# A change to a kernel

A Trainium2 kernel in raw Bass. Each change is traced through the code before it is run; then its result is given, and at the end why.

## The inputs

From the reference program:

~~~python
D_MODEL = 1024
BATCH = 1
SEQ = 512
DEPTH = 1
GRID_W = 64
CTX_LEN = 256
RET_HEADS = 4
RET_DK = D_MODEL // RET_HEADS
RET_DV = 2 * D_MODEL // RET_HEADS
RET_CHUNK = 128
DIFF_DH = 64
DIFF_HEADS = D_MODEL // (2 * DIFF_DH)
DIFF_DV = 2 * DIFF_DH
Q_BLOCK = 128
N_EXPERTS = 32
TOP_K = 4
D_FF = D_MODEL
SWIGLU_LIMIT = 7.0
SWIGLU_ALPHA = 1.702
MOE_BLOCK = 128
ROPE_BASE = 10000.0
EPS = 1e-6
RET_QK_W = RET_HEADS * RET_DK
RET_V_W = RET_HEADS * RET_DV
DIFF_QK_W = DIFF_HEADS * 2 * DIFF_DH
DIFF_V_W = DIFF_HEADS * DIFF_DV
IN_SPLITS = (RET_QK_W, RET_QK_W, RET_V_W, RET_V_W, DIFF_QK_W, DIFF_QK_W, DIFF_V_W, D_MODEL, D_MODEL)
IN_COLS = sum(IN_SPLITS)
kernel_name = "hybrid_retention_diffattn_moe_dit_block"
_drawn_inputs = setup_inputs
def setup_inputs(seed: int = 0) -> dict:
    key = jax.random.key(seed)
    ks = jax.random.split(key, 32)
    f32 = jnp.float32
    nrm = lambda k, shape, s: jax.random.normal(k, shape, f32) * s
    decay_base = jnp.asarray(np.log(2.0 ** (5 + np.arange(RET_HEADS)) - 1.0), f32)
    return {
        "x": nrm(ks[0], (BATCH, SEQ, D_MODEL), 1.0),
        "c": nrm(ks[1], (BATCH, D_MODEL), 1.0),
        "ctx": nrm(ks[2], (BATCH, CTX_LEN, D_MODEL), 1.0),
        "c_ctx": nrm(ks[3], (D_MODEL,), 1.0),
        "norm1_g": 1.0 + nrm(ks[4], (DEPTH, D_MODEL), 0.1),
        "norm2_g": 1.0 + nrm(ks[5], (DEPTH, D_MODEL), 0.1),
        "w_mod": nrm(ks[6], (DEPTH, D_MODEL, 6 * D_MODEL), 0.5 * D_MODEL ** -0.5),
        "b_mod": nrm(ks[7], (DEPTH, 6 * D_MODEL), 0.02),
        "w_in": nrm(ks[8], (DEPTH, D_MODEL, IN_COLS), D_MODEL ** -0.5),
        "ret_decay_logit": decay_base[None, None, :] + nrm(ks[9], (DEPTH, 2, RET_HEADS), 0.1),
        "ret_norm_g": 1.0 + nrm(ks[10], (DEPTH, RET_HEADS, RET_DV), 0.1),
        "diff_q_norm_g": 1.0 + nrm(ks[11], (DEPTH, DIFF_DH), 0.1),
        "diff_k_norm_g": 1.0 + nrm(ks[12], (DEPTH, DIFF_DH), 0.1),
        "diff_lambda": nrm(ks[13], (DEPTH, 4, DIFF_DH), 0.1),
        "diff_norm_g": 1.0 + nrm(ks[14], (DEPTH, DIFF_DV), 0.1),
        "w_br_ret": nrm(ks[15], (DEPTH, RET_V_W, D_MODEL), RET_V_W ** -0.5),
        "w_br_diff": nrm(ks[16], (DEPTH, DIFF_V_W, D_MODEL), DIFF_V_W ** -0.5),
        "w_out": nrm(ks[17], (DEPTH, D_MODEL, D_MODEL), D_MODEL ** -0.5),
        "router_w": nrm(ks[18], (DEPTH, D_MODEL, N_EXPERTS), D_MODEL ** -0.5),
        "router_b": nrm(ks[19], (DEPTH, N_EXPERTS), 0.01),
        "exp_w1": nrm(ks[20], (DEPTH, N_EXPERTS, D_MODEL, 2 * D_FF), D_MODEL ** -0.5),
        "exp_b1": nrm(ks[21], (DEPTH, N_EXPERTS, 2 * D_FF), 0.02),
        "exp_w2": nrm(ks[22], (DEPTH, N_EXPERTS, D_FF, D_MODEL), D_FF ** -0.5),
        "exp_b2": nrm(ks[23], (DEPTH, N_EXPERTS, D_MODEL), 0.02),
    }
def setup_inputs(seed=0):
    import zlib
    import numpy as np
    out = dict(_drawn_inputs(seed))
    spreads = {}
    factors = {'ret_norm_g': 3.147,
     'diff_q_norm_g': 5.822,
     'diff_k_norm_g': 6.012,
     'diff_lambda': 8.0,
     'diff_norm_g': 2.776,
     'router_b': 4.099,
     'exp_b1': 8.0,
     'exp_b2': 8.0}
    for name, (base, spread) in spreads.items():
        noise = np.random.default_rng([zlib.crc32(name.encode()), seed]).standard_normal(out[name].shape)
        drawn = base * np.exp(spread * noise) if base else spread * noise
        out[name] = __import__('jax').numpy.asarray(drawn.astype(out[name].dtype))
    for name, factor in factors.items():
        out[name] = (out[name] * factor).astype(out[name].dtype)
    return out
~~~

## The kernel

This version passes the check below. Parts that the changes do not touch are left out, as marked.

~~~python
from contextlib import ExitStack
import concourse.bass as bass
from concourse import mybir
F32 = mybir.dt.float32
F32R = mybir.dt.float32r
BF16 = mybir.dt.bfloat16
I32 = mybir.dt.int32
U32 = mybir.dt.uint32
ALU = mybir.AluOpType
ACT = mybir.ActivationFunctionType
AX = mybir.AxisListType
P = 128
D = 1024
KC = D // P
L = 512
LT = L // P
C = 256
CT = C // P
T = L + C
TT = T // P
COL = 512
KH = 4
NRAW = 4
NSPL = 2
ERAW = 6
ESPL = 4
RET_HEADS = 4
DK = D // RET_HEADS
DV = 2 * D // RET_HEADS
GRID_W = 64
GRID_H = L // GRID_W
DH = 64
HG = 4
GROUPS = 2
N_EXPERTS = 32
TOP_K = 4
LIMIT = 7.0
ALPHA = 1.702
EPS = 1e-6
LAMBDA_INIT = 0.2
MAX_BLOCKS = L * TOP_K // P - 1 + N_EXPERTS
OVER = MAX_BLOCKS - N_EXPERTS
ITEMS = MAX_BLOCKS + 1
RQ, RK, RV, RG, DQ, DKK, DVV, GA, GB = 0, 1024, 2048, 4096, 6144, 7168, 8192, 9216, 10240
MOD0, MOD_N = 0, 24
RET0, RET_N = 24, 8
# ... lines 47 to 51 left out
C_ID = 0
C_TRI = C_ID + P
C_WIN = C_TRI + P
WIN = 2 * L - P
C_ROPE_R = C_WIN + WIN
C_ROPE_D = C_ROPE_R + 2 * GRID_H + 2 * GRID_W
C_IOTA = C_ROPE_D + LT * 2 * DH
C_TOK = C_IOTA + N_EXPERTS
C_THR = C_TOK + LT
C_CODE = C_THR + 1
C_EXP = C_CODE + 1
C_EYE3 = C_EXP + 1
N_CONST = C_EYE3 + N_EXPERTS
A_WORDS = 17920
A_X, A_BMOD, A_SQ = 0, 6144, 12288
A_RAWQK = 0
A_QT, A_KT, A_V, A_GATE, A_DEC, A_TMP = 3072, 4096, 5632, 8704, 10752, 12288
A_ACC = A_WORDS - 4096
A_PROB = 0
A_AT = 3072
A_OY, A_DV, A_DQT, A_DKT = 4608, 5632, 8704, 10752
A_ACC2 = 0
A_XN = 4096
A_GFB, A_GAB, A_A2B, A_SH2B = 8192, 9216, 10240, 11264
A_H2T = 0
A_HT = 12288
A_BIAS = 14336
A_BSRC, A_BR = 10240, 1024
A_TX = 13824
A_GAP = 13312
A_RT = 15872
A_EW = 10240
A_XG, A_Y, A_GS, A_LS, A_TH, A_AC = 0, 1024, 2048, 2560, 3072, 9216
def at(i, per, k):
    return i * per + k
class Steps:
    def __init__(self, eng, sem, base=0):
        self.eng, self.sem, self.base, self.k = eng, sem, base, 0
    def did(self, ins):
        ins.then_inc(self.sem, 1)
        self.k += 1
    def wait(self):
        self.eng.wait_ge(self.sem, self.base + self.k)
def build(nc, a, scratch):
    mod_d, h2_d, list_d, acc_d, accr_d = scratch
    ctx = ExitStack()
    with ctx:
        def sb(name, shape, dt=F32):
            return ctx.enter_context(nc.sbuf_tensor(name, shape, dt))
        def sem(name):
            return ctx.enter_context(nc.semaphore(name))
        cst = sb("cst", [P, N_CONST])
        raw = sb("raw", [P, NRAW, KH, COL])
        whi = sb("whi", [P, NSPL, KH, COL], F32R)
        wlo = sb("wlo", [P, NSPL, KH, COL], F32R)
        hhi = sb("hhi", [P, KC, T], F32R)
# ... lines 108 to 110 left out
        ar = sb("ar", [P, A_WORDS])
        cc = sb("cc", [P, KC, 2])
        ct = sb("ct", [P, KC, 2])
        mcols = sb("mcols", [P, 5, KC])
        ones = sb("ones", [P, 16])
        ss = sb("ss", [P, 16])
        sm = sb("sm", [P, 16])
        rs = sb("rs", [P, 16])
# ... lines 119 to 123 left out
        lam = sb("lam", [P, 8])
        nmx = sb("nmx", [P, 2, 2])
        den = sb("den", [P, 2, 2])
        rd = sb("rd", [P, 2, 2])
        sel = sb("sel", [P, P], BF16)
        small = sb("small", [P, 32])
        def F(off, *shape):
            n = 1
            for s in shape:
                n *= s
            v = ar[:, off:off + n]
            if len(shape) == 1:
                return v
            names = "abc"[:len(shape)]
            return v.rearrange("p (%s) -> p %s" % (" ".join(names), " ".join(names)),
                               **{names[k]: shape[k] for k in range(len(shape) - 1)})
        ps = ctx.enter_context(nc.psum_tensor("ps", [P, 8, 512], F32))
# ... lines 141 to 148 left out
        mod_stored = sem("mod_stored")
        mod_cols = sem("mod_cols")
# ... lines 151 to 163 left out
        mod_rows = sem("mod_rows")
# ... lines 165 to 169 left out
        h_lo = sem("h_lo")
        mod_vec = sem("mod_vec")
        pre_done = sem("pre_done")
        r_head = sem("r_head")
        r_exp = sem("r_exp")
        r_arg = sem("r_arg")
        r_step = sem("r_step")
# ... lines 177 to 214 left out
        ov_done = sem("ov_done")
        ob_out = sem("ob_out")
        ob_sum = sem("ob_sum")
        ob_rstd = sem("ob_rstd")
        yd_done = sem("yd_done")
# ... lines 220 to 290 left out
        def R(*shape):
            n = 1
            for x in shape:
                n *= x
            rt[0] += n
            assert rt[0] <= A_WORDS
            return F(rt[0] - n, *shape)
# ... lines 298 to 314 left out
        def act_gate(act, hi, used, base, done):
            per = 0
            for cg in range(2):
                hi(base, per, 0, 2 * cg + 2)
                hi(base, per, 0, 2 * cg + 3)
                used(base, per, 0, 2 * cg + 1)
                for f in range(4):
                    c = 4 * cg + f
                    if c >= 2:
                        act.wait_ge(gg_out, done + c - 1)
                    act.activation(F(A_TMP if base == GA0 else A_OY, 2, 512)[:, c % 2, :], ps[:, c, :],
                                   ACT.Tanh, scale=0.5).then_inc(gg_tanh, 1)
        def bias_thirds(dve, tl, bias):
            V = nc.vector
# ... lines 329 to 346 left out
        def dve_gate(dve, lo, base, done):
            V = nc.vector
# ... lines 349 to 367 left out
        def _(sp):
            def load(src, base, per, i, j, cols=COL):
                m = base - RET0 + j - NRAW + 1
                if base == MOD0:
                    if j >= NRAW:
                        sp.wait_ge(mod_used, j - NRAW + 1)
                elif isinstance(i, int) and per * i + base - RET0 + j < NRAW:
                    sp.wait_ge(mod_used, MOD_N - NRAW + j + 1)
                else:
                    sp.wait_ge(hi_made, at(i, per, m))
                    sp.wait_ge(lo_made, at(i, per, m))
                dst = raw[:, j % NRAW, :, :]
                if cols != COL:
                    dst = dst.rearrange("p k (s n) -> p (k s) n", n=cols)
                sp.dma_start(dst, src).then_inc(raw_loaded[j % NRAW], 16)
            def rows(w, r0, c0, n=COL):
                return w[r0:r0 + KH * P, c0:c0 + n].rearrange("(k p) n -> p k n", p=P)
            w_in, w_mod = a["w_in"], a["w_mod"]
# ... lines 386 to 390 left out
            for j in range(NRAW, MOD_N):
                load(rows(w_mod, (j % 2) * KH * P, (j // 2) * COL), MOD0, 0, 0, j)
            def ret_head(h, js):
                for j in js:
                    if j < 2:
                        load(w_in[:, bass.ds(h * DK + (RQ, RK)[j], DK)].rearrange("(k p) n -> p k n", p=P),
                             RET0, RET_N, h, j, cols=DK)
                    elif j < 6:
                        c0 = RV if j < 4 else RG
                        load(w_in[(j % 2) * KH * P:(j % 2 + 1) * KH * P, bass.ds(h * DV + c0, DV)].rearrange(
                            "(k p) n -> p k n", p=P), RET0, RET_N, h, j)
                    else:
                        load(a["w_br_ret"][bass.ds(h * DV, DV), (j - 6) * COL:(j - 5) * COL].rearrange(
                            "(k p) n -> p k n", p=P), RET0, RET_N, h, j)
            ret_head(0, range(NRAW))
            sp.wait_ge(mod_rows, 12)
            sp.dma_start(mod_d, F(A_BMOD, 6 * D)[0:2, :]).then_inc(mod_stored, 16)
            sp.wait_ge(mod_stored, 16)
            for k, (r, c0) in enumerate([(0, 0), (0, D), (1, 0), (1, D)]):
                sp.dma_start(mcols[:, k, :], mod_d[r, c0:c0 + D].rearrange("(k p) -> p k", p=P),
                             allow_slow_non_contiguous=True).then_inc(mod_cols, 16)
            ret_head(0, range(NRAW, RET_N))
            with sp.Fori(1, RET_HEADS) as h:
                ret_head(h, range(RET_N))
            for j in range(4):
                load(rows(w_in, (j % 2) * KH * P, GA + (j // 2) * COL), GA0, 0, 0, j)
            def diff_group(g, js):
                for j in js:
                    if j < 6:
                        c0 = (DQ, DKK, DVV)[j // 2]
                        load(w_in[(j % 2) * KH * P:(j % 2 + 1) * KH * P, bass.ds(g * COL + c0, COL)].rearrange(
                            "(k p) n -> p k n", p=P), DIFF0, DIFF_N, g, j)
                    else:
                        load(a["w_br_diff"][bass.ds(g * COL, COL), (j - 6) * COL:(j - 5) * COL].rearrange(
                            "(k p) n -> p k n", p=P), DIFF0, DIFF_N, g, j)
# ... lines 426 to 434 left out
            sp.wait_ge(gg_out, 16)
            for t in range(LT):
                sp.dma_start(F(A_XN, LT, D)[:, t, :], a["x"][t * P:(t + 1) * P, :]).then_inc(x_again, 16)
            for off, src in ((A_GFB, mod_d[0:1, 5 * D:6 * D]), (A_GAB, mod_d[0:1, 2 * D:3 * D]),
                             (A_A2B, mod_d[0:1, 4 * D:5 * D]), (A_SH2B, mod_d[0:1, 3 * D:4 * D]),
                             (A_HT, a["norm2_g"])):
                sp.dma_start(F(off, D), src.broadcast_to((P, D))).then_inc(vec2, 16)
            sp.wait_ge(m_lo, KC)
            sp.dma_start(rw[:, :, :], a["router_w"].rearrange("(k p) n -> p k n", p=P)).then_inc(vec2, 16)
            sp.dma_start(rb[:, :], a["router_b"].broadcast_to((P, N_EXPERTS))).then_inc(vec2, 16)
            W1COL = (0, 2, 1, 3)
            def moe_block(e, i, j):
# ... lines 447 to 532 left out
            def hold():
                pool.sem_inc(pool_tick, 1)
            def rstd(src, n, mean, st, out=None, m0=0):
                hold()
                st.did(pool.tensor_scalar(sm[:, m0:m0 + n], src, 1.0 / mean, EPS, ALU.mult, ALU.add))
                st.wait()
                return pool.tensor_tensor(out=rs[:, 0:n] if out is None else out, in0=sm[:, m0:m0 + n],
                                          in1=half[:, 0:n], op=ALU.pow)
# ... lines 541 to 578 left out
            def gather():
                pool.indirect_dma_start(F(A_XG, D), None, h2_d,
                                        bass.IndirectOffsetOnAxis(ap=nxt[:, 0:1], axis=0)).then_inc(gathered, 16)
# ... lines 582 to 617 left out
        def _(act):
            def hi(base, per, i, j):
                s = j % NRAW
                if not (isinstance(i, int) and per * i + base + j - RET0 < NSPL):
                    act.wait_ge(w_used, at(i, per, base - RET0 + j - NSPL + 1))
                act.wait_ge(raw_loaded[s], at(i, 16 * per // NRAW, 16 * (base // NRAW + j // NRAW + 1)))
                act.activation(whi[:, j % NSPL, :, :], raw[:, s, :, :], ACT.Copy).then_inc(hi_made, 1)
            act.wait_ge(s_cvec, 32)
            act.activation(ct[:, :, :], cc[:, :, :], ACT.Tanh, scale=0.5).then_inc(c_tanh, 1)
            act.wait_ge(r_arg, 1)
            act.activation(lgt[:, 1, :], lgt[:, 0, :], ACT.Exp).then_inc(r_exp, 1)
            act.activation(lam[:, 2:4], lam[:, 0:2], ACT.Exp).then_inc(r_exp, 1)
            for t in range(TT):
                act.wait_ge(s_x, 16 * TT)
                if t:
                    act.wait_ge(x_sq, t)
                act.activation(F(A_SQ, D), F(A_X, TT, D)[:, t, :], ACT.Square,
                               accum_out=ss[:, t:t + 1]).then_inc(x_sq, 1)
            act.wait_ge(mod_vec, 1)
            for k in range(KC):
                act.wait_ge(h_turned, k + 1)
                act.activation(hhi[:, k, 0:L], ps[:, 2 * (k % 4), :], ACT.Identity,
                               bias=mcols[:, 0, k:k + 1], scale=mcols[:, 1, k:k + 1]).then_inc(h_hi, 1)
                act.activation(hhi[:, k, L:T], ps[:, 2 * (k % 4) + 1, 0:C], ACT.Identity,
                               bias=mcols[:, 2, k:k + 1], scale=mcols[:, 3, k:k + 1]).then_inc(h_hi, 1)
            hi(RET0, RET_N, 0, 0)
            hi(RET0, RET_N, 0, 1)
            def used(base, per, i, j):
                act.wait_ge(w_used, at(i, per, base - RET0 + j + 1))
            with act.Fori(0, RET_HEADS) as h:
                B = (RET0, RET_N, h)
                act.wait_ge(r_head, at(h, 3, 3))
                act.activation(F(A_DEC, 1536)[:, 0:WIN], F(A_DEC, 1536)[:, 0:WIN], ACT.Exp).then_inc(r_exp, 1)
                act.activation(F(A_DEC, 1536)[:, WIN:WIN + 640], cst[:, C_WIN + 256:C_WIN + WIN], ACT.Exp,
                               scale=hs[:, 0:1], bias=hs[:, 2:3]).then_inc(r_exp, 1)
                act.activation(F(A_TMP, 1024)[:, 0:640], cst[:, C_WIN + 256:C_WIN + WIN], ACT.Exp,
                               scale=hs[:, 1:2], bias=hs[:, 3:4]).then_inc(r_exp, 1)
                hi(*B, 2)
                hi(*B, 3)
                used(*B, 1)
                rawqk = F(A_RAWQK, 4, L)
                for f in range(4):
                    act.activation(rawqk[:, f, :], ps[:, f, :], ACT.Copy,
                                   scale=DK ** -0.5 if f < 2 else 1.0).then_inc(qk_out, 1)
                act.activation(F(A_KT, 2, T)[:, :, L:T], ps[:, 4, :].rearrange("p (c n) -> p c n", c=2),
                               ACT.Copy).then_inc(qk_out, 1)
# ... lines 664 to 690 left out
            with act.Fori(0, GROUPS) as g:
                B = (DIFF0, DIFF_N, g)
# ... lines 693 to 695 left out
                def tile_out(n, bank):
                    act.activation(rawt[:, n % TT, :], ps[:, bank, :], ACT.Copy).then_inc(q_raw, 1)
# ... lines 698 to 723 left out
                NU = LT * HG
                def softmax(u):
                    act.wait_ge(mx_done, at(g, NU, u + 1))
                    for s in range(2):
                        act.activation(F(A_PROB, 2, 2, T)[:, u % 2, s, :],
                                       psf[:, (u % 2) * 1536 + s * T:(u % 2) * 1536 + (s + 1) * T],
                                       ACT.Exp, bias=nmx[:, u % 2, s:s + 1], scale=DH ** -0.5,
                                       accum_out=den[:, u % 2, s:s + 1]).then_inc(p_done, 1)
                def turned_out(u):
                    act.wait_ge(at_turned, at(g, NU, u + 1))
                    act.activation(F(A_AT, 2, T)[:, u % 2, :], psf[:, (u % 2) * 1536:(u % 2) * 1536 + T],
                                   ACT.Copy).then_inc(at_out, 1)
                def y_high(qt):
                    act.wait_ge(yd_turned, at(g, LT, qt + 1))
                    act.activation(yhi[:, :, qt * P:(qt + 1) * P],
                                   ps[:, 6 + qt % 2, :].rearrange("p (c n) -> p c n", c=HG),
                                   ACT.Identity, scale=dng[:, 0:1]).then_inc(yd_hi, 1)
                softmax(0)
                for u in range(NU):
                    turned_out(u)
                    if u + 1 < NU:
                        softmax(u + 1)
                    if u % HG == 2 and u > HG:
                        y_high(u // HG - 1)
                y_high(LT - 1)
                hi(*B, 8)
                hi(*B, 9)
            act_gate(act, hi, used, GB0, 8)
            for c in range(KC):
                act.wait_ge(m_sum, c + 1)
                act.activation(hhi[:, c, 0:L], F(A_ACC, KC, L)[:, c, :], ACT.Copy, scale=0.5).then_inc(m_hi, 1)
            for j in range(2, 4):
                hi(OUT0, 0, 0, j)
            for t in range(LT):
# ... lines 758 to 760 left out
                act.activation(F(A_ACC2, D), F(A_XN, LT, D)[:, t, :], ACT.Square,
                               accum_out=ss[:, t:t + 1]).then_inc(n2_sq, 1)
            act.wait_ge(n2_sq, LT)
            for t in range(LT):
# ... lines 765 to 772 left out
            def hi_e(i, j):
                if isinstance(i, int):
                    act.wait_ge(w_used, MOE0 - RET0)
                else:
                    act.wait_ge(e_used, at(i, MOE_N, j - ESPL + 1))
                act.wait_ge(e_loaded[j % ERAW], at(i, 16 * MOE_N // ERAW, 16 * (j // ERAW + 1)))
                act.activation(e_whi[j % ESPL], e_raw[j % ERAW], ACT.Copy).then_inc(e_hi, 1)
            xthi = yhi[:, 0:2, :].rearrange("p a (k n) -> p (a k) n", n=P)
            acthi = ylo[:, 0:2, :].rearrange("p a (k n) -> p (a k) n", n=P)
            def x_high(n):
                for q in range(2):
                    act.wait_ge(xt_turned, n + q)
                    act.activation(xthi[:, 4 * q:4 * q + 4, :], ps[:, q, :].rearrange("p (c n) -> p c n", c=4),
                                   ACT.Copy).then_inc(xt_hi, 1)
# ... lines 787 to 794 left out
                    def tanh(hf):
                        act.wait_ge(glu_min, at(i, 2, hf + 1))
                        act.activation(F(A_TH, COL), F(A_GS, COL), ACT.Tanh, scale=0.5 * ALPHA).then_inc(glu_tanh, 1)
                    def act_high(hf):
                        act.wait_ge(act_turned, at(i, 2, hf + 1))
                        act.activation(acthi[:, 4 * hf:4 * hf + 4, :],
                                       ps[:, 2 * hf, :].rearrange("p (c n) -> p c n", c=4),
                                       ACT.Copy, scale=0.5).then_inc(act_hi, 1)
# ... lines 803 to 820 left out
        def _(dve):
            V = nc.vector
            st = Steps(dve, dve_pre)
            def lo(base, per, i, j):
                s = j % NRAW
                dve.wait_ge(hi_made, at(i, per, base - RET0 + j + 1))
                dve.wait_ge(raw_loaded[s], at(i, 16 * per // NRAW, 16 * (base // NRAW + j // NRAW + 1)))
                V.tensor_tensor(wlo[:, j % NSPL, :, :], raw[:, s, :, :], whi[:, j % NSPL, :, :].bitcast(F32),
                                ALU.subtract).then_inc(lo_made, 1)
            def branch_ready(base, per, i, done, f):
                if f % 4 == 3:
                    dve.wait_ge(w_used, at(i, per, base - RET0 + 6 + f // 4 + 1))
                else:
                    dve.wait_ge(done, at(i, 6, f // 4 * 3 + f % 4 + 1))
# ... lines 835 to 878 left out
            dve.wait_ge(s_const, 16)
            dve.wait_ge(s_bmod, 16)
            bm = F(A_BMOD, 12, COL)
            for c in range(12):
                dve.wait_ge(mod_used, 2 * c + 2)
                V.tensor_tensor(bm[0:2, c, :], ps[0:2, c % 8, :], bm[0:2, c, :], ALU.add).then_inc(mod_rows, 1)
            dve.wait_ge(x_rstd, 1)
            for t in range(TT):
                V.tensor_scalar(F(A_X, TT, D)[:, t, :], F(A_X, TT, D)[:, t, :], rs[:, t:t + 1], None,
                                ALU.mult).then_inc(x_normed, 1)
            dve.wait_ge(mod_cols, 64)
            st.did(V.scalar_tensor_tensor(out=mcols[:, 1, :], in0=mcols[:, 1, :], scalar=1.0, in1=mcols[:, 4, :],
                                          op0=ALU.add, op1=ALU.mult))
            V.scalar_tensor_tensor(out=mcols[:, 3, :], in0=mcols[:, 3, :], scalar=1.0, in1=mcols[:, 4, :],
                                   op0=ALU.add, op1=ALU.mult).then_inc(mod_vec, 1)
            dve.wait_ge(mod_vec, 1)
            tm = F(A_SQ, 2, COL)
            for k in range(KC):
                for s, (n0, n1) in enumerate(((0, L), (L, T))):
                    dve.wait_ge(h_hi, 2 * k + s + 1)
                    if k:
                        dve.wait_ge(h_lo, 2 * (k - 1) + s + 1)
                    st.did(V.tensor_scalar(tm[:, s, 0:n1 - n0], ps[:, 2 * (k % 4) + s, 0:n1 - n0],
                                           mcols[:, 2 * s + 1, k:k + 1], mcols[:, 2 * s, k:k + 1], ALU.mult, ALU.add))
                    st.wait()
                    V.tensor_tensor(hlo[:, k, n0:n1], tm[:, s, 0:n1 - n0], hhi[:, k, n0:n1].bitcast(F32),
                                    ALU.subtract).then_inc(h_lo, 1)
            acc = F(A_ACC, KC, L)
            st.did(V.memset(acc[:, 0:KC, :], 0.0))
            dve.wait_ge(h_lo, 2 * KC)
            st.wait()
            lo(RET0, RET_N, 0, 0)
            RS = 7
            with dve.Fori(0, RET_HEADS) as h:
                B = (RET0, RET_N, h)
                sr = Steps(dve, r_step, h * RS)
# ... lines 915 to 985 left out
            with dve.Fori(0, GROUPS) as g:
                B = (DIFF0, DIFF_N, g)
                NQ = LT + TT
                NU = LT * HG
                DS = 8 * 7 + 2 * 2 + 4 * NU + 2 * LT
                sd = Steps(dve, d_step, g * DS)
                lo(*B, 1)
                lo(*B, 2)
                lo(*B, 3)
                rawt = F(A_PROB, TT, 512)
                def norm_rope(n):
# ... lines 997 to 1002 left out
                    sd.did(V.tensor_tensor(sq[:, 2, :], r, r, ALU.mult))
                    sd.wait()
                    V.tensor_reduce(ss[:, 0:8], heads(sq[:, 2, :]), AX.X, ALU.add).then_inc(q_sum, 1)
                    sd.did(V.tensor_tensor(heads(r), heads(r), gqk[:, is_k, :].unsqueeze(1).broadcast_to((P, 8, DH)),
                                           ALU.mult))
                    sd.wait()
                    if t < LT:
                        tab = cst[:, C_ROPE_D + t * 2 * DH:C_ROPE_D + (t + 1) * 2 * DH]
# ... lines 1011 to 1021 left out
                        sd.did(V.tensor_tensor(r, sq[:, 0, :], sq[:, 1, :], ALU.add))
                        sd.wait()
                    dve.wait_ge(q_rstd, at(g, NQ, n + 1))
                    V.tensor_tensor(heads(r), heads(r), rs[:, 0:8].unsqueeze(2).broadcast_to((P, 8, DH)),
# ... lines 1026 to 1035 left out
                lo(*B, 7)
                def biggest(u):
                    dve.wait_ge(s_done, at(g, NU, u + 1))
                    s0 = (u % 2) * 1536
                    sd.did(V.tensor_reduce(nmx[:, u % 2, :], psf[:, s0:s0 + 2 * T].rearrange(
                        "p (s n) -> p s n", s=2), AX.X, ALU.max))
                    sd.wait()
                    V.tensor_scalar(nmx[:, u % 2, :], nmx[:, u % 2, :], -(DH ** -0.5), None, ALU.mult).then_inc(mx_done, 1)
                def combine(u):
                    pr = F(A_PROB, 2, 2, T)[:, u % 2]
                    dve.wait_ge(p_done, at(g, 2 * NU, 2 * u + 2))
                    sd.did(V.reciprocal(rd[:, u % 2, :], den[:, u % 2, :]))
                    sd.wait()
                    sd.did(V.tensor_tensor(rd[:, u % 2, 1:2], rd[:, u % 2, 1:2], lam[:, 5:6], ALU.mult))
                    sd.wait()
                    sd.did(V.tensor_scalar(pr[:, 1, :], pr[:, 1, :], rd[:, u % 2, 1:2], None, ALU.mult))
                    sd.wait()
                    V.scalar_tensor_tensor(out=pr[:, 0, :], in0=pr[:, 0, :], scalar=rd[:, u % 2, 0:1], in1=pr[:, 1, :],
                                           op0=ALU.mult, op1=ALU.add).then_inc(a_done, 1)
                def out_tile(qt):
                    ob = F(A_OY, 2, 512)
                    heads = lambda v: v.rearrange("p (g d) -> p g d", d=2 * DH)
                    dve.wait_ge(ov_done, at(g, NU, HG * qt + HG))
                    sd.did(V.tensor_copy(ob[:, 0, :], ps[:, 6 + qt % 2, :]))
                    sd.wait()
                    if qt:
                        dve.wait_ge(yd_turned, at(g, LT, qt))
                    sd.did(V.tensor_tensor(ob[:, 1, :], ob[:, 0, :], ob[:, 0, :], ALU.mult))
                    sd.wait()
                    V.tensor_reduce(ss[:, 8:12], heads(ob[:, 1, :]), AX.X, ALU.add).then_inc(ob_sum, 1)
                    dve.wait_ge(ob_rstd, at(g, LT, qt + 1))
                    V.tensor_tensor(heads(ob[:, 1, :]), heads(ob[:, 0, :]),
                                    rs[:, 8:12].unsqueeze(2).broadcast_to((P, HG, 2 * DH)), ALU.mult).then_inc(yd_done, 1)
                def y_low(qt):
                    dve.wait_ge(yd_hi, at(g, LT, qt + 1))
                    cols = lambda v: v[:, :, qt * P:(qt + 1) * P]
                    V.scalar_tensor_tensor(out=cols(ylo), in0=ps[:, 6 + qt % 2, :].rearrange("p (c n) -> p c n", c=HG),
                                           scalar=dng[:, 0:1], in1=cols(yhi).bitcast(F32), op0=ALU.mult,
                                           op1=ALU.subtract).then_inc(yd_lo, 1)
                for u in range(NU):
                    biggest(u)
                    combine(u)
                    if u % HG == 1 and u > HG:
                        out_tile(u // HG - 1)
                    if u % HG == 3 and u > HG:
                        y_low(u // HG - 1)
                out_tile(LT - 1)
                y_low(LT - 1)
                dve.wait_ge(acc_zeroed, 1)
# ... lines 1085 to 1196 left out
            def x_low(n):
                for q in range(2):
                    dve.wait_ge(xt_hi, n + q)
                    V.tensor_tensor(xtlo[:, 4 * q:4 * q + 4, :], ps[:, q, :].rearrange("p (c n) -> p c n", c=4),
                                    xthi[:, 4 * q:4 * q + 4, :].bitcast(F32), ALU.subtract).then_inc(xt_lo, 1)
            def lo_e(i, j):
                dve.wait_ge(e_hi, at(i, MOE_N, j + 1))
                dve.wait_ge(e_loaded[j % ERAW], at(i, 16 * MOE_N // ERAW, 16 * (j // ERAW + 1)))
                V.tensor_tensor(e_wlo[j % ESPL], e_raw[j % ERAW], e_whi[j % ESPL].bitcast(F32),
                                ALU.subtract).then_inc(e_lo, 1)
# ... lines 1207 to 1211 left out
            MS = 4
# ... lines 1213 to 1215 left out
                    def used(j):
                        dve.wait_ge(e_used, at(i, MOE_N, j + 1))
                    def glu(hf):
                        used(4 * hf + 1)
                        V.tensor_scalar(F(A_GS, COL), ps[:, 2 + 2 * hf, :], LIMIT, None, ALU.min).then_inc(glu_min, 1)
                    def activate(hf):
                        used(4 * hf + 3)
                        ms.did(V.tensor_scalar(F(A_LS, COL), ps[:, 3 + 2 * hf, :], -LIMIT, LIMIT, ALU.max, ALU.min))
                        dve.wait_ge(glu_tanh, at(i, 2, hf + 1))
                        ms.did(V.scalar_tensor_tensor(out=F(A_GS, COL), in0=F(A_TH, COL), scalar=1.0, in1=F(A_GS, COL),
                                                      op0=ALU.add, op1=ALU.mult))
                        ms.wait()
                        V.scalar_tensor_tensor(out=F(A_AC, 2, COL)[:, hf, :], in0=F(A_LS, COL), scalar=1.0,
                                               in1=F(A_GS, COL), op0=ALU.add, op1=ALU.mult).then_inc(act_done, 1)
                    def act_low(hf):
                        dve.wait_ge(act_hi, at(i, 2, hf + 1))
                        V.scalar_tensor_tensor(out=actlo[:, 4 * hf:4 * hf + 4, :],
                                               in0=ps[:, 2 * hf, :].rearrange("p (c n) -> p c n", c=4), scalar=0.5,
                                               in1=acthi[:, 4 * hf:4 * hf + 4, :].bitcast(F32), op0=ALU.mult,
                                               op1=ALU.subtract).then_inc(act_lo, 1)
# ... lines 1236 to 1263 left out
        def _(pe):
            def mm(out, lhsT, rhs, start, stop, skip=False):
                return pe.matmul(out, lhsT, rhs, start=start, stop=stop, skip_group_check=skip)
            def split_ready(base, per, i, j):
                pe.wait_ge(lo_made, at(i, per, base - RET0 + j + 1))
# ... lines 1269 to 1285 left out
            def branch(base, per, i, done, ready):
                for jj in range(2):
                    j = 6 + jj
                    split_ready(base, per, i, j)
                    for f in range(4):
                        c = 4 * jj + f
                        ready(c)
                        for kq in range(KH):
# ... lines 1294 to 1298 left out
                            last = mm(o, wl, yhi[:, kq, :], False, kq == KH - 1)
                        last.then_inc(done if f < 3 else w_used, 1)
            def gates(base, ready):
                for cg in range(2):
# ... lines 1303 to 1315 left out
                                last = mm(o, wl, hhi[:, kk, 0:L], False, kk == KC - 1)
                        last.then_inc(w_used, 1)
            pe.wait_ge(c_silu, 1)
            for c in range(12):
                for kh in range(2):
                    j = 2 * c + kh
                    pe.wait_ge(raw_loaded[j % NRAW], 16 * (j // NRAW + 1))
                    if c >= 8 and kh == 0:
                        pe.wait_ge(mod_rows, c - 7)
                    for kq in range(KH):
                        kk = KH * kh + kq
                        last = mm(ps[0:2, c % 8, :], ct[:, kk, :], raw[:, j % NRAW, kq, :], kk == 0, kk == KC - 1)
                    last.then_inc(mod_used, 1)
            pe.wait_ge(s_const, 16)
            pe.wait_ge(x_normed, TT)
            pe.wait_ge(mod_rows, 12)
            for k in range(KC):
                if k >= 4:
                    pe.wait_ge(h_lo, 2 * (k - 4) + 2)
                for t in range(TT):
                    o = ps[:, 2 * (k % 4) + t // LT, (t % LT) * P:(t % LT + 1) * P]
                    last = pe.transpose(o, F(A_X, TT, D)[:, t, k * P:(k + 1) * P], ident)
                last.then_inc(h_turned, 1)
            pe.wait_ge(h_lo, 2 * KC)
            with pe.Fori(0, RET_HEADS) as h:
                B = (RET0, RET_N, h)
                for s in range(2):
# ... lines 1343 to 1359 left out
                def v_ready(t):
                    if t == 3:
                        pe.wait_ge(qk_out, at(h, 5, 1))
                    elif t > 3:
                        pe.wait_ge(qk_out, at(h, 5, t - 2))
                proj_tokens(*B, 2, TT, lambda t: (5 + t) % 8, v_ready)
                def g_ready(t):
                    if t < 2:
                        pe.wait_ge(qk_out, at(h, 5, 4 + t))
                    else:
                        pe.wait_ge(v_out, at(h, TT, t - 1))
# ... lines 1371 to 1400 left out
            with pe.Fori(0, GROUPS) as g:
                B = (DIFF0, DIFF_N, g)
                NQ, NU = LT + TT, LT * HG
                pe.wait_ge(gg_out, 8)
                proj_tokens(*B, 0, LT, lambda t: t)
                def k_ready(t):
                    if t >= 4:
                        pe.wait_ge(q_raw, at(g, NQ, t - 3))
                proj_tokens(*B, 2, TT, lambda t: (4 + t) % 8, k_ready)
                def turn(n):
                    pe.wait_ge(q_ready, at(g, NQ, n + 1))
                    if n % NQ >= 2:
                        pe.wait_ge(q_out, at(g, NQ, n - 1))
                    for c in range(HG):
                        last = pe.transpose(ps[:, 2 + (n % 2), c * P:(c + 1) * P],
                                            F(A_PROB, TT, 512)[:, n % TT, c * P:(c + 1) * P], ident)
                    last.then_inc(q_turned, 1)
# ... lines 1418 to 1420 left out
                def dv_ready(t):
                    pe.wait_ge(q_raw, at(g, NQ, LT + t + 1))
# ... lines 1423 to 1442 left out
                def turn_probs(u):
                    pe.wait_ge(a_done, at(g, NU, u + 1))
                    s0 = (u % 2) * 1536
                    for m in range(TT):
                        last = pe.transpose(psf[:, s0 + m * P:s0 + (m + 1) * P],
                                            F(A_PROB, 2, 2, T)[:, u % 2, 0, m * P:(m + 1) * P], ident)
                    last.then_inc(at_turned, 1)
                def values(u):
                    qt, c = u // HG, u % HG
                    pe.wait_ge(at_out, at(g, NU, u + 1))
                    for m in range(TT):
                        last = mm(ps[:, 6 + qt % 2, c * P:(c + 1) * P], F(A_AT, 2, T)[:, u % 2, m * P:(m + 1) * P],
                                  vv[:, m, c * P:(c + 1) * P], m == 0, m == TT - 1)
                    last.then_inc(ov_done, 1)
                def turn_y(qt):
                    pe.wait_ge(yd_done, at(g, LT, qt + 1))
                    for c in range(HG):
                        last = pe.transpose(ps[:, 6 + qt % 2, c * P:(c + 1) * P],
                                            F(A_OY, 2, 512)[:, 1, c * P:(c + 1) * P], ident)
                    last.then_inc(yd_turned, 1)
# ... lines 1463 to 1466 left out
                for u in range(NU):
                    turn_probs(u)
                    if u >= 1:
                        if (u - 1) % HG == 0 and u - 1 >= 2 * HG:
                            pe.wait_ge(yd_lo, at(g, LT, (u - 1) // HG - 1))
                        values(u - 1)
                    if u % HG == 2 and u > HG:
                        turn_y(u // HG - 1)
                    if u + 2 < NU:
                        pe.wait_ge(at_out, at(g, NU, u + 1))
                        scores(u + 2)
                values(NU - 1)
# ... lines 1479 to 1530 left out
            def turn_x():
                for q in range(2):
                    for c in range(4):
                        k = 4 * q + c
                        last = pe.transpose(ps[:, q, c * P:(c + 1) * P], F(A_XG, D)[:, k * P:(k + 1) * P], ident)
                    last.then_inc(xt_turned, 1)
# ... lines 1537 to 1576 left out
                    def turn_act(hf):
                        pe.wait_ge(act_done, at(i, 2, hf + 1))
                        for c in range(4):
                            last = pe.transpose(ps[:, 2 * hf, c * P:(c + 1) * P],
                                                F(A_AC, 2, COL)[:, hf, c * P:(c + 1) * P], ident)
                        last.then_inc(act_turned, 1)
# ... lines 1583 to 1596 left out
_INS = {
# ... lines 1598 to 1611 left out
    def angles(half, pos):
        inv = np.float32(10000.0) ** (-np.arange(half, dtype=np.float32) / np.float32(half))
        return pos.astype(np.float32)[None, :] * inv.astype(np.float32)[:, None]
# ... lines 1615 to 1637 left out
def kernel(**inputs):
# ... lines 1639 to 1643 left out
    for name, shape in _INS.items():
        arrays[f"in_{name}"] = np.ascontiguousarray(np.asarray(inputs[name]).reshape(shape))
        aps[name] = nc.dram_tensor(f"in_{name}", shape, F32, kind="ExternalInput").ap()
    arrays["in_consts"] = constants(np)
    aps["consts"] = nc.dram_tensor("in_consts", (P, N_CONST), F32, kind="ExternalInput").ap()
    aps["out"] = nc.dram_tensor("out_x", (L, D), F32, kind="ExternalOutput").ap()
    scratch = (
        nc.dram_tensor("mod_rows_d", (2, 6 * D), F32, kind="Internal").ap(),
        nc.dram_tensor("h2_d", (L + P, D), F32, kind="Internal").ap(),
        nc.dram_tensor("list_d", (L * N_EXPERTS, 2), I32, kind="Internal").ap(),
        nc.dram_tensor("acc_d", (L + P, D), F32, kind="Internal").ap(),
        nc.dram_tensor("accr_d", (P, 4096), F32, kind="Internal").ap(),
# ... lines 1656 to 1660 left out
~~~

## The check

Each version is built for the chip and then run in the instruction-level simulator with its race detector on. The run must end, and the outputs must be finite and agree with the reference within bounds. A version can fail by a data race, a semaphore race, a deadlock, NaN or inf, wrong values, a read of memory that it has not written, or a refusal by the build. The simulator fills memory that was never written with NaN and refuses most reads of bytes that still belong to an earlier tile.

## Change 1, to the kernel above

~~~diff
--- before.py
+++ after.py
@@ -82,6 +82,10 @@
 A_RT = 15872
 A_EW = 10240
 A_XG, A_Y, A_GS, A_LS, A_TH, A_AC = 0, 1024, 2048, 2560, 3072, 9216
+MOD_A = 2 * D // COL
+MOD_BEFORE = {3: (4, 5, 6), 4: (7,), 5: (8,), 6: (9,), 7: (10,)}
+def mod_bank(c):
+    return c if c < MOD_A else 6 + c % 2
 def at(i, per, k):
     return i * per + k
 class Steps:
@@ -124,7 +128,9 @@
         lam = sb("lam", [P, 8])
         nmx = sb("nmx", [P, 2, 2])
         den = sb("den", [P, 2, 2])
-        rd = sb("rd", [P, 2, 2])
+        rd = sb("rd", [P, 2, HG, 2])
+        ratio = sb("ratio", [P, 2, 1])
+        yscale = sb("yscale", [P, HG])
         sel = sb("sel", [P, P], BF16)
         small = sb("small", [P, 32])
         def F(off, *shape):
@@ -402,14 +408,7 @@
                     else:
                         load(a["w_br_ret"][bass.ds(h * DV, DV), (j - 6) * COL:(j - 5) * COL].rearrange(
                             "(k p) n -> p k n", p=P), RET0, RET_N, h, j)
-            ret_head(0, range(NRAW))
-            sp.wait_ge(mod_rows, 12)
-            sp.dma_start(mod_d, F(A_BMOD, 6 * D)[0:2, :]).then_inc(mod_stored, 16)
-            sp.wait_ge(mod_stored, 16)
-            for k, (r, c0) in enumerate([(0, 0), (0, D), (1, 0), (1, D)]):
-                sp.dma_start(mcols[:, k, :], mod_d[r, c0:c0 + D].rearrange("(k p) -> p k", p=P),
-                             allow_slow_non_contiguous=True).then_inc(mod_cols, 16)
-            ret_head(0, range(NRAW, RET_N))
+            ret_head(0, range(RET_N))
             with sp.Fori(1, RET_HEADS) as h:
                 ret_head(h, range(RET_N))
             for j in range(4):
@@ -435,6 +434,7 @@
             sp.wait_ge(gg_out, 16)
             for t in range(LT):
                 sp.dma_start(F(A_XN, LT, D)[:, t, :], a["x"][t * P:(t + 1) * P, :]).then_inc(x_again, 16)
+            sp.wait_ge(mod_stored, 32)
             for off, src in ((A_GFB, mod_d[0:1, 5 * D:6 * D]), (A_GAB, mod_d[0:1, 2 * D:3 * D]),
                              (A_A2B, mod_d[0:1, 4 * D:5 * D]), (A_SH2B, mod_d[0:1, 3 * D:4 * D]),
                              (A_HT, a["norm2_g"])):
@@ -633,13 +633,21 @@
                     act.wait_ge(x_sq, t)
                 act.activation(F(A_SQ, D), F(A_X, TT, D)[:, t, :], ACT.Square,
                                accum_out=ss[:, t:t + 1]).then_inc(x_sq, 1)
+            act.wait_ge(mod_rows, MOD_A)
+            act.dma_start(mod_d[:, 0:2 * D], F(A_BMOD, 6 * D)[0:2, 0:2 * D]).then_inc(mod_stored, 16)
+            act.wait_ge(mod_stored, 16)
+            for k, (r, c0) in enumerate([(0, 0), (0, D), (1, 0), (1, D)]):
+                act.dma_start(mcols[:, k, :], mod_d[r, c0:c0 + D].rearrange("(k p) -> p k", p=P),
+                              allow_slow_non_contiguous=True).then_inc(mod_cols, 16)
             act.wait_ge(mod_vec, 1)
             for k in range(KC):
                 act.wait_ge(h_turned, k + 1)
-                act.activation(hhi[:, k, 0:L], ps[:, 2 * (k % 4), :], ACT.Identity,
+                act.activation(hhi[:, k, 0:L], ps[:, 2 * (k % 3), :], ACT.Identity,
                                bias=mcols[:, 0, k:k + 1], scale=mcols[:, 1, k:k + 1]).then_inc(h_hi, 1)
-                act.activation(hhi[:, k, L:T], ps[:, 2 * (k % 4) + 1, 0:C], ACT.Identity,
+                act.activation(hhi[:, k, L:T], ps[:, 2 * (k % 3) + 1, 0:C], ACT.Identity,
                                bias=mcols[:, 2, k:k + 1], scale=mcols[:, 3, k:k + 1]).then_inc(h_hi, 1)
+            act.wait_ge(mod_rows, 12)
+            act.dma_start(mod_d[:, 2 * D:6 * D], F(A_BMOD, 6 * D)[0:2, 2 * D:6 * D]).then_inc(mod_stored, 16)
             hi(RET0, RET_N, 0, 0)
             hi(RET0, RET_N, 0, 1)
             def used(base, per, i, j):
@@ -733,6 +741,12 @@
                     act.wait_ge(at_turned, at(g, NU, u + 1))
                     act.activation(F(A_AT, 2, T)[:, u % 2, :], psf[:, (u % 2) * 1536:(u % 2) * 1536 + T],
                                    ACT.Copy).then_inc(at_out, 1)
+                def out_squares(qt):
+                    act.wait_ge(ov_done, at(g, NU, HG * qt + HG))
+                    for c in range(HG):
+                        ins = act.activation(F(A_OY, 2, 512)[:, 0, c * P:(c + 1) * P], ps[:, 6 + qt % 2, c * P:(c + 1) * P],
+                                             ACT.Square, scale=rd[:, qt % 2, c, 0:1], accum_out=ss[:, 8 + c:9 + c])
+                    ins.then_inc(ob_sum, 1)
                 def y_high(qt):
                     act.wait_ge(yd_turned, at(g, LT, qt + 1))
                     act.activation(yhi[:, :, qt * P:(qt + 1) * P],
@@ -743,8 +757,11 @@
                     turned_out(u)
                     if u + 1 < NU:
                         softmax(u + 1)
-                    if u % HG == 2 and u > HG:
+                    if u % HG == 0 and u:
+                        out_squares(u // HG - 1)
+                    if u % HG == 3 and u > HG:
                         y_high(u // HG - 1)
+                out_squares(LT - 1)
                 y_high(LT - 1)
                 hi(*B, 8)
                 hi(*B, 9)
@@ -879,9 +896,11 @@
             dve.wait_ge(s_const, 16)
             dve.wait_ge(s_bmod, 16)
             bm = F(A_BMOD, 12, COL)
-            for c in range(12):
+            def mod_row(c):
                 dve.wait_ge(mod_used, 2 * c + 2)
-                V.tensor_tensor(bm[0:2, c, :], ps[0:2, c % 8, :], bm[0:2, c, :], ALU.add).then_inc(mod_rows, 1)
+                V.tensor_tensor(bm[0:2, c, :], ps[0:2, mod_bank(c), :], bm[0:2, c, :], ALU.add).then_inc(mod_rows, 1)
+            for c in range(MOD_A):
+                mod_row(c)
             dve.wait_ge(x_rstd, 1)
             for t in range(TT):
                 V.tensor_scalar(F(A_X, TT, D)[:, t, :], F(A_X, TT, D)[:, t, :], rs[:, t:t + 1], None,
@@ -894,15 +913,19 @@
             dve.wait_ge(mod_vec, 1)
             tm = F(A_SQ, 2, COL)
             for k in range(KC):
+                if k >= 3:
+                    for c in MOD_BEFORE[k]:
+                        mod_row(c)
                 for s, (n0, n1) in enumerate(((0, L), (L, T))):
                     dve.wait_ge(h_hi, 2 * k + s + 1)
                     if k:
                         dve.wait_ge(h_lo, 2 * (k - 1) + s + 1)
-                    st.did(V.tensor_scalar(tm[:, s, 0:n1 - n0], ps[:, 2 * (k % 4) + s, 0:n1 - n0],
+                    st.did(V.tensor_scalar(tm[:, s, 0:n1 - n0], ps[:, 2 * (k % 3) + s, 0:n1 - n0],
                                            mcols[:, 2 * s + 1, k:k + 1], mcols[:, 2 * s, k:k + 1], ALU.mult, ALU.add))
                     st.wait()
                     V.tensor_tensor(hlo[:, k, n0:n1], tm[:, s, 0:n1 - n0], hhi[:, k, n0:n1].bitcast(F32),
                                     ALU.subtract).then_inc(h_lo, 1)
+            mod_row(11)
             acc = F(A_ACC, KC, L)
             st.did(V.memset(acc[:, 0:KC, :], 0.0))
             dve.wait_ge(h_lo, 2 * KC)
@@ -987,7 +1010,7 @@
                 B = (DIFF0, DIFF_N, g)
                 NQ = LT + TT
                 NU = LT * HG
-                DS = 8 * 7 + 2 * 2 + 4 * NU + 2 * LT
+                DS = 8 * 7 + 2 * 2 + 3 * NU + LT
                 sd = Steps(dve, d_step, g * DS)
                 lo(*B, 1)
                 lo(*B, 2)
@@ -1043,42 +1066,41 @@
                     V.tensor_scalar(nmx[:, u % 2, :], nmx[:, u % 2, :], -(DH ** -0.5), None, ALU.mult).then_inc(mx_done, 1)
                 def combine(u):
                     pr = F(A_PROB, 2, 2, T)[:, u % 2]
+                    r = rd[:, u // HG % 2, u % HG, :]
                     dve.wait_ge(p_done, at(g, 2 * NU, 2 * u + 2))
-                    sd.did(V.reciprocal(rd[:, u % 2, :], den[:, u % 2, :]))
+                    sd.did(V.reciprocal(r, den[:, u % 2, :]))
                     sd.wait()
-                    sd.did(V.tensor_tensor(rd[:, u % 2, 1:2], rd[:, u % 2, 1:2], lam[:, 5:6], ALU.mult))
+                    sd.did(V.scalar_tensor_tensor(out=ratio[:, u % 2, :], in0=r[:, 1:2], scalar=den[:, u % 2, 0:1],
+                                                  in1=lam[:, 5:6], op0=ALU.mult, op1=ALU.mult))
                     sd.wait()
-                    sd.did(V.tensor_scalar(pr[:, 1, :], pr[:, 1, :], rd[:, u % 2, 1:2], None, ALU.mult))
-                    sd.wait()
-                    V.scalar_tensor_tensor(out=pr[:, 0, :], in0=pr[:, 0, :], scalar=rd[:, u % 2, 0:1], in1=pr[:, 1, :],
+                    V.scalar_tensor_tensor(out=pr[:, 0, :], in0=pr[:, 1, :], scalar=ratio[:, u % 2, :], in1=pr[:, 0, :],
                                            op0=ALU.mult, op1=ALU.add).then_inc(a_done, 1)
                 def out_tile(qt):
-                    ob = F(A_OY, 2, 512)
                     heads = lambda v: v.rearrange("p (g d) -> p g d", d=2 * DH)
-                    dve.wait_ge(ov_done, at(g, NU, HG * qt + HG))
-                    sd.did(V.tensor_copy(ob[:, 0, :], ps[:, 6 + qt % 2, :]))
-                    sd.wait()
+                    dve.wait_ge(ob_rstd, at(g, LT, qt + 1))
                     if qt:
                         dve.wait_ge(yd_turned, at(g, LT, qt))
-                    sd.did(V.tensor_tensor(ob[:, 1, :], ob[:, 0, :], ob[:, 0, :], ALU.mult))
+                    sd.did(V.tensor_tensor(yscale[:, :], rs[:, 8:12], rd[:, qt % 2, :, 0:1].rearrange("p g o -> p (g o)"),
+                                           ALU.mult))
                     sd.wait()
-                    V.tensor_reduce(ss[:, 8:12], heads(ob[:, 1, :]), AX.X, ALU.add).then_inc(ob_sum, 1)
-                    dve.wait_ge(ob_rstd, at(g, LT, qt + 1))
-                    V.tensor_tensor(heads(ob[:, 1, :]), heads(ob[:, 0, :]),
-                                    rs[:, 8:12].unsqueeze(2).broadcast_to((P, HG, 2 * DH)), ALU.mult).then_inc(yd_done, 1)
+                    V.tensor_tensor(heads(F(A_OY, 2, 512)[:, 1, :]), heads(ps[:, 6 + qt % 2, :]),
+                                    yscale[:, :].unsqueeze(2).broadcast_to((P, HG, 2 * DH)), ALU.mult).then_inc(yd_done, 1)
                 def y_low(qt):
                     dve.wait_ge(yd_hi, at(g, LT, qt + 1))
                     cols = lambda v: v[:, :, qt * P:(qt + 1) * P]
                     V.scalar_tensor_tensor(out=cols(ylo), in0=ps[:, 6 + qt % 2, :].rearrange("p (c n) -> p c n", c=HG),
                                            scalar=dng[:, 0:1], in1=cols(yhi).bitcast(F32), op0=ALU.mult,
                                            op1=ALU.subtract).then_inc(yd_lo, 1)
+                biggest(0)
                 for u in range(NU):
-                    biggest(u)
+                    if u + 1 < NU:
+                        biggest(u + 1)
                     combine(u)
-                    if u % HG == 1 and u > HG:
+                    if u % HG == 2 and u > HG:
                         out_tile(u // HG - 1)
-                    if u % HG == 3 and u > HG:
-                        y_low(u // HG - 1)
+                    if u % HG == 0 and u > HG:
+                        y_low(u // HG - 2)
+                y_low(LT - 2)
                 out_tile(LT - 1)
                 y_low(LT - 1)
                 dve.wait_ge(acc_zeroed, 1)
@@ -1316,26 +1338,32 @@
                                 last = mm(o, wl, hhi[:, kk, 0:L], False, kk == KC - 1)
                         last.then_inc(w_used, 1)
             pe.wait_ge(c_silu, 1)
-            for c in range(12):
+            def mod_product(c):
                 for kh in range(2):
                     j = 2 * c + kh
                     pe.wait_ge(raw_loaded[j % NRAW], 16 * (j // NRAW + 1))
-                    if c >= 8 and kh == 0:
-                        pe.wait_ge(mod_rows, c - 7)
+                    if c >= MOD_A + 2 and kh == 0:
+                        pe.wait_ge(mod_rows, c - 1)
                     for kq in range(KH):
                         kk = KH * kh + kq
-                        last = mm(ps[0:2, c % 8, :], ct[:, kk, :], raw[:, j % NRAW, kq, :], kk == 0, kk == KC - 1)
+                        last = mm(ps[0:2, mod_bank(c), :], ct[:, kk, :], raw[:, j % NRAW, kq, :], kk == 0, kk == KC - 1)
                     last.then_inc(mod_used, 1)
+            for c in range(MOD_A):
+                mod_product(c)
             pe.wait_ge(s_const, 16)
             pe.wait_ge(x_normed, TT)
-            pe.wait_ge(mod_rows, 12)
+            pe.wait_ge(mod_rows, MOD_A)
             for k in range(KC):
-                if k >= 4:
-                    pe.wait_ge(h_lo, 2 * (k - 4) + 2)
+                if k >= 3:
+                    for c in MOD_BEFORE[k]:
+                        mod_product(c)
+                    pe.wait_ge(h_lo, 2 * (k - 3) + 2)
                 for t in range(TT):
-                    o = ps[:, 2 * (k % 4) + t // LT, (t % LT) * P:(t % LT + 1) * P]
+                    o = ps[:, 2 * (k % 3) + t // LT, (t % LT) * P:(t % LT + 1) * P]
                     last = pe.transpose(o, F(A_X, TT, D)[:, t, k * P:(k + 1) * P], ident)
                 last.then_inc(h_turned, 1)
+            mod_product(11)
+            pe.wait_ge(mod_rows, 12)
             pe.wait_ge(h_lo, 2 * KC)
             with pe.Fori(0, RET_HEADS) as h:
                 B = (RET0, RET_N, h)
@@ -1470,7 +1498,7 @@
                         if (u - 1) % HG == 0 and u - 1 >= 2 * HG:
                             pe.wait_ge(yd_lo, at(g, LT, (u - 1) // HG - 1))
                         values(u - 1)
-                    if u % HG == 2 and u > HG:
+                    if u % HG == 3 and u > HG:
                         turn_y(u // HG - 1)
                     if u + 2 < NU:
                         pe.wait_ge(at_out, at(g, NU, u + 1))
~~~

### Trace

1. The diff, hunk by hunk.
- Constants: `MOD_A` = 4, `MOD_BEFORE`, `mod_bank(c)` (banks 0 to 3, then 6 and 7).
- Buffers: `rd` becomes [P,2,4,2]; new `ratio`, `yscale`.
- SP: the `mod_d` store and the `mcols` loads leave, with their waits on `mod_rows` and `mod_stored`.
- SP: new `wait_ge(mod_stored, 32)` before the broadcasts.
- ACT: stores `mod_d` in two parts, loads `mcols`, reads banks `2*(k%3)`.
- ACT: new `out_squares` (writes `A_OY` slot 0 and `ss[:, 8:12]`, increments `ob_sum`); `y_high` moves to `u % HG == 3`.
- DVE: `mod_row` interleaved with the h loop; `DS`, `combine`, `out_tile` and the loop order change.
- PE: `mod_product` interleaved with the transposes; `turn_y` moves to `u % HG == 3`.

2. Modulation banks. Products 0 to 3 use banks 0 to 3; the k=0 transposes overwrite banks 0 and 1 after `pe.wait_ge(mod_rows, MOD_A)`. Products 4 and 5 are the first users of banks 6 and 7. Product c≥6 waits `mod_rows >= c - 1`, so row c-2, the reader of the same bank, is done (c=6 waits 5, c=11 waits 10). Transposes of k≥3 wait `h_lo >= 2*(k-3)+2`, which follows `h_hi` of k-3, so both readers have left the bank pair.

3. A cycle in the modulation phase? PE at k=3 runs products 4, 5, then needs `mod_rows >= 5`. DVE reaches `mod_row(4)` after k=0..2, whose transposes PE has already issued; it needs `mod_used >= 10`, given by product 4. At k=7, product 10 needs `mod_rows >= 9`; row 8 runs at DVE's k=5. Product 11 needs row 9 (DVE k=6). SP load j needs `mod_used >= j-3`, always an earlier product. ACT's `wait_ge(mod_rows, 12)` comes after all its `h_hi` increments and before `hi(RET0, ..., 0)`; SP's fifth retention load waits on that `hi`, which needs only the first loads. The chain runs through.

4. `mod_stored` and `mod_d`. The first store is waited at 16 before the `mcols` loads, which read columns 0 to 2D, written by rows 0 to 3. The second store is issued later by the same engine, so 16 means the first store alone, and SP's 32 covers both.

5. Who protects the source of the second store? It reads `ar[0:2, 8192:12288]` (`A_BMOD` 6144 plus 2048 to 6144 words). Before the change `mod_vec` followed `mod_cols`, which followed `mod_stored >= 16` for the whole store, so every later write into `ar` came after its completion. Now the only wait for 32 is SP's, after `gg_out >= 16`. `A_DEC` = 10752 with 1536 words spans 10752 to 12288, inside that source. In the loop at h=0, ACT runs `act.activation(F(A_DEC, 1536)[:, 0:WIN], ...)` and the next activation into `WIN:WIN + 640`, over all partitions, after `r_head >= 3` only. `dma_start` is only an issue; the Trainium skill, "DMA: Bandwidth & Descriptors", states that the completion semaphore is the ordering an author has. The ACT lines from the store to these writes are all printed: waits on `raw_loaded`, `r_head`, none on `mod_stored`. `r_head` comes from left-out lines that the diff does not touch, and the diff adds `mod_stored >= 32` on SP alone. The DMA read and the ACT writes of words 10752 to 12288 on partitions 0 and 1 are unordered: a write-after-read race. `A_V` (5632 to 8704) and `A_GATE` (8704 to 10752) overlap the same source; their writers are left out.

6. `DS`. Old: `biggest` 1 and `combine` 3 per u, `out_tile` 2 per qt, matching `4*NU + 2*LT`. New: 1 + 2 per u and 1 per qt, matching `3*NU + LT`.

7. Arithmetic. New `pr0 = p1 * (den0/den1 * lam) + p0`, which is the old row times `den0`. Rows are queries on partitions, so the PSUM output is scaled back by `rd[..., 0]` = 1/den0 in the Square's `scale` and in `yscale`. Values agree. Operands: a [P,1] scale in SBUF, one PSUM input to `tensor_tensor`; all legal.

8. A cycle in the attention loop? DVE: `biggest(0)`, `biggest(1)`, `combine(0)`, `biggest(2)`. `biggest(u+1)` needs `scores(u+1)`, which PE issues in trip u-1 after `at_out >= u`, which needs `combine(u-1)`, earlier on DVE. The prologue for u=0,1 and `scores` are left out. For qt=0: ACT `out_squares(0)` at u=4 needs `ov_done >= 4` (`values(3)`, PE trip 4); DVE `out_tile(0)` at u=6; PE `turn_y(0)` in trip 7; ACT `y_high(0)` at u=7 after `softmax(8)`, which needs `biggest(8)` (DVE trip 7, `scores(8)` from PE trip 6); DVE `y_low(0)` at u=8; PE waits `yd_lo >= 1` in trip 9. Tail: `y_low(1)` at 12, `turn_y(2)` in trip 15, `y_low(2)`, `out_tile(3)`, `y_low(3)`. Counts stay four per group and no wait points backwards.

9. Reuse of the small buffers. `nmx[u+1]` overwrites the bias of `softmax(u-1)`; `combine(u-1)` waited its `p_done`. `den` slot: `softmax(u+2)` follows `turned_out(u+1)`, after `a_done` of `combine(u)`. `rd[qt%2]` is rewritten from `combine(4qt+8)`; `out_tile(qt)` at 4qt+6 waited `ob_rstd`, after the last square, and its `yscale` step was waited. `rd` is written before `out_squares` through `a_done`, `at_out`, `ov_done`. Bank 6+qt%2: ACT reads, then DVE after `ob_rstd`, PE after `yd_done`, ACT, DVE. These close.

10. `out_squares` neighbours. Only the fourth square increments `ob_sum`; the columns are disjoint. Slot 0 of `A_OY` is rewritten at the next qt after waits that lead through `yd_turned` for qt≥1 (`y_high(qt-1)` precedes). The Pool reader of `ss[:, 8:12]` is left out; `y_high(qt-1)` follows `ob_rstd` of qt-1, so that read is done.

11. Weighing. Steps 2 to 4 and 6 to 10 close on printed lines. Step 5 does not: the second store's read of the `A_BMOD` rows lost the completion wait that stood before the arena's reuse, and the first retention head writes `A_DEC` on every schedule without it. The transfer is short, so values would likely survive, but the detector checks ordering. The run is expected to stop at the start of the retention loop with a data race in SBUF.

Verdict before the run: it fails with a data race (chance of passing: 6 in 100).

### Result

The version failed with a data race.

~~~text
RaceCondition: Single-core race (core 0)
WRITE(ar) without proper synchronization with prior op READ(ar) that updates mod_stored to 32, but this WRITE only waited on mod_stored >= 16. The prior op is SDMA packets on HWDGE queue of Activation (qActDynamicHW) engines 0,1 (#5 on engine 0).
Prior Instruction I-1124 : ACT DMACopy wait:S[mod_rows]>=12 out=[dt.float32@mod_rows_d_set+2048:[[6144, 2], [1, 4096]]] in=[dt.float32@ar_set+8192:[[17920, 2], [1, 4096]]] queue=qActDynamicHW mode=Copy oob_is_err=True cce_op=AluOpType.bypass single_packet=False ant_dge_precooked=True  update:S[mod_stored]+=16
Current Instruction I-1965 : DVE TensorScalarPtr wait:S[r_head]>=R[DVE_tmp_1962] out=[dt.float32@ar_set+10752:[[17920, 128], [1, 896]]] in=[dt.float32@cst_set+256:[[1879, 128], [1, 896]], 0, dt.float32@hs_set:[[8, 128], [1, 1]]] op0=AluOpType.max reverse0=False op1=AluOpType.mult reverse1=False apply_transpose=False is_tensor_scalar_addr=False is_scalar_tensor_tensor=False is_tensor_tensor_scan=False negate_second_output=False  update:S[r_step]++1
~~~

## Trying a fix

Step 5 found this fault: the store raising `mod_stored` to 32 still reads words 8192 to 12288. The message's overwriter is a left-out DVE write at 10752, ahead of step 5's ACT writes. Both writing engines need the full count before their retention loops, with the split store kept.

~~~diff
--- before.py
+++ after.py
@@ -653,4 +653,5 @@
             def used(base, per, i, j):
                 act.wait_ge(w_used, at(i, per, base - RET0 + j + 1))
+            act.wait_ge(mod_stored, 32)
             with act.Fori(0, RET_HEADS) as h:
                 B = (RET0, RET_N, h)
@@ -933,4 +934,5 @@
             lo(RET0, RET_N, 0, 0)
             RS = 7
+            dve.wait_ge(mod_stored, 32)
             with dve.Fori(0, RET_HEADS) as h:
                 B = (RET0, RET_N, h)
~~~

Each wait precedes every write of its engine's retention loop, and 32 is the sum of both stores, so the read has ended. No cycle arises: the second store needs `mod_rows` 12, and DVE runs `mod_row(11)` before its wait. No counter changes. Remaining risks are a left-out Pool write into the same words that follows neither engine, and an attention fault hidden so far; the printed attention lines close on recount, so a pass is likely. Chance of passing: 84 in 100.

The patched version passed the check.

The pass confirms that the full count of `mod_stored` closes the reported pair, and it was not run on a chip. The patch cures the fault and keeps the split store, giving up its overlap with the loop's first DVE work. "Both writing engines need the full count" is not shown: ACT is likely covered through `r_head`. That DVE's write comes first rests on left-out lines.

## Why change 1 failed

The rule comes from the Trainium skill, "DMA: Bandwidth & Descriptors": the completion semaphore, at its full increment, is the ordering a kernel author has for a DMA. Before the change `dve.wait_ge(mod_cols, 64)` protected the write, because one store of all of `mod_d` completed before the `mcols` loads were issued.

On a chip nothing orders the pair either. A late transfer would put `A_DEC` values into `mod_d` columns 4608 to 5504, which feed `A_A2B` and `A_GFB`. How often that happens depends on timing (not run).

The trace in hindsight. Step 5 decided it, and its source range, overlap and lost completion wait hold. It named ACT's activations as the writer, while the race was reported at a DVE write in left-out lines. ACT's first activation works in place on `A_DEC`, which implied an earlier writer. The patched version differs from the failing one by two waits, so its pass supports steps 2 to 4 and 6 to 10 as well. The `A_V` and `A_GATE` overlaps came out ordered in the patched version. Steps 5, 8, 9 and 10 leaned on left-out lines (`r_head`, `scores`, Pool's `ob_rstd`, the Pool reader), so step 11's "close on printed lines" is false of steps 8, 9 and 10. Step 11's "values would likely survive" is a guess, not run.

To carry over. When a store out of a shared SBUF arena is split or delayed, check its source as well as its destination: every engine whose compute next writes those words must be ordered, directly or through a chain, after the completion of that DMA, as here by a wait for its full completion count.
